# A change to a kernel

A Trainium2 kernel in raw Bass. Each change is traced through the code before it is run; then its result is given, and at the end why.

## The inputs

From the reference program:

~~~python
D_MODEL = 1024
BATCH = 1
SEQ = 128
DEPTH = 1
DEC_BATCH = 1
DEC_SEQ = 1024
PAST_LEN = 256
GRID_W = 64
MIX_WIDTH = D_MODEL
POOL_WIDTH = MIX_WIDTH // 4
POOL_WINDOWS = (2, 4, 8, 16)
N_POOL_GROUPS = len(POOL_WINDOWS)
POOL_GROUP = POOL_WIDTH // N_POOL_GROUPS
NA_WIDTH = MIX_WIDTH // 2
NA_HEAD_DIM = 64
NA_HEADS = NA_WIDTH // NA_HEAD_DIM
NA_ROWS = 8
NA_COLS = 16
Q_BLOCK = 128
DN_WIDTH = MIX_WIDTH - POOL_WIDTH - NA_WIDTH
DN_HEAD_DIM = 64
DN_HEADS = DN_WIDTH // DN_HEAD_DIM
DN_CONV = 4
DN_CHUNK = 64
N_EXPERTS = 16
N_EXPERT_GROUPS = 4
EXPERTS_PER_GROUP = N_EXPERTS // N_EXPERT_GROUPS
TOP_K = 2
D_EXPERT = 512
IN_SIZES = (POOL_WIDTH, NA_WIDTH, NA_WIDTH, NA_WIDTH, 3 * DN_WIDTH, DN_WIDTH, 2 * DN_HEADS, 2 * DN_HEADS)
IN_WIDTH = sum(IN_SIZES)
EPS = 1e-6
F32 = jnp.float32
kernel_name = 'hybrid_pool_natten_deltanet_moe_diffusion_step'
~~~

The reference program's inputs, by name, type and shape:

~~~text
x_prompt: float32 [1, 128, 1024]
x_sample: float32 [1, 1024, 1024]
cache_na_k: float32 [1, 1, 8, 256, 64]
cache_na_v: float32 [1, 1, 8, 256, 64]
state_dn: float32 [1, 1, 2, 4, 64, 64]
c: float32 [1, 1024]
c_ctx: float32 [1024]
norm1_g: float32 [1, 1024]
norm2_g: float32 [1, 1024]
w_ada: float32 [1, 1024, 6144]
b_ada: float32 [1, 6144]
w_in: float32 [1, 1024, 2832]
w_out: float32 [1, 1024, 1024]
w_pool: float32 [1, 4, 64, 64]
pool_scale: float32 [1, 256]
q_norm_g: float32 [1, 64]
k_norm_g: float32 [1, 64]
rpb: float32 [1, 8, 15, 31]
dn_conv_w: float32 [1, 4, 768]
dn_a_log: float32 [1, 2, 4]
dn_dt_bias: float32 [1, 2, 4]
dn_norm_g: float32 [1, 64]
w_router: float32 [1024, 16]
b_router: float32 [16]
w_gate: float32 [1, 16, 1024, 512]
w_up: float32 [1, 16, 1024, 512]
w_down: float32 [1, 16, 512, 1024]
~~~

## The kernel

This version passes the check below. Parts that the changes do not touch are left out, as marked.

~~~python
import concourse.bass as bass
# ... lines 2 to 7 stand in the diff
P = 128
D = 1024
KD = D // P
CTX, LAT = 128, 1024
N_TOK = CTX + LAT
# ... lines 13 to 17 left out
PAST = 256
N_EXP, GRP, TOP = 16, 4, 2
FF = 512
EPS = 1e-6
NEG = -1e30
GRID = 64
RPB_W = 31
RPB_REP = 66
RPB_ROW = RPB_REP * RPB_W
POOL_PAD = 8
POOL_CTX = POOL_PAD
POOL_LAT = POOL_CTX + CTX + POOL_PAD
POOL_ROW = POOL_LAT + LAT + POOL_PAD
CONV_CTX = 1
# ... lines 32 to 37 stand in the diff
COL_Q = COL_POOL + POOL_W
COL_K = COL_Q + NA_W
COL_V = COL_K + NA_W
COL_DN = COL_V + NA_W
COL_Z = COL_DN + 3 * DN_W
CST = {}
_at = 0
for _name, _n in (("ident", P), ("tri_f", P), ("tri_b", P), ("block", P), ("strict_f", P), ("strict_b", P),
                  ("level_f", 6 * P), ("level_b", 6 * P), ("colmask", GRID), ("before", P), ("ones", P),
                  ("grid16", 16), ("token", NT), ("over_id", OVER)):
    CST[_name] = (_at, _n)
    _at += _n
CST_W = _at
# ... lines 51 to 56 stand in the diff
        n = 1
        for x in shape:
            n *= x
        assert at + n <= s.WORDS, (at, n)
        v = arena[:, at:at + n]
        if len(shape) == 2:
            v = v.rearrange("p (a b) -> p a b", a=shape[0])
# ... lines 64 to 69 stand in the diff
    s.ident, s.tri_f, s.tri_b, s.block = cst("ident"), cst("tri_f"), cst("tri_b"), cst("block")
    s.strict_f, s.strict_b = cst("strict_f"), cst("strict_b")
    s.level_f, s.level_b = cst("level_f", 6, P), cst("level_b", 6, P)
    s.colmask, s.before, s.ones = cst("colmask"), cst("before"), cst("ones")
    s.grid16, s.token, s.over_id = cst("grid16"), cst("token"), cst("over_id")
    at = CST_W
    s.mod_a1 = view(at, KD, 2); at += 16
    s.mod_b1 = view(at, KD, 2); at += 16
    s.gain1 = view(at, KD); at += 8
    s.gain2 = view(at, KD); at += 8
# ... lines 80 to 88 left out
    s.silu = view(B, KD, 2)
    s.cond = view(B + 16, KD, 2)
    s.mod = view(B + 32, 6 * D)
    s.ada_ring = [view(B + 32 + 6 * D + i * 4096, KD, 512) for i in range(4)]
    s.b_ada = view(B + 32 + 6 * D + 4 * 4096, 6 * D)
    s.hT = view(B, KD, N_TOK)
# ... lines 95 to 100 left out
    s.w_ring = [view(37876 + 4096 * i, KD * 512) for i in range(2)]
# ... lines 102 to 123 left out
    at = 28516
# ... lines 125 to 138 left out
    at = 37876
# ... lines 140 to 153 left out
    s.w_out = view(21604, KD, D)
# ... lines 155 to 157 left out
    s.h2T = view(27648, KD, N_TOK)
# ... lines 159 to 161 left out
    s.w_router = view(41984, KD, N_EXP)
# ... lines 163 to 165 left out
    at = 52000
# ... lines 167 to 172 left out
    at = 27648
# ... lines 174 to 181 left out
        s.route[name] = view(at, N_EXP); at += N_EXP
    s.over_cmp = view(at, OVER, N_EXP)
    s.we_ring = [view(3072 + 4096 * i, 4096) for i in range(6)]
    s.hg = [view(27648 + 2048 * i, 2, D) for i in range(2)]
    s.hgT = [view(31744 + 2048 * i, KD, CAP) for i in range(2)]
# ... lines 187 to 192 stand in the diff
    s.y_hi = [view(14336 + D * i, D) for i in range(2)]
    s.y_lo = [view(16384 + D * i, D) for i in range(2)]
    s.big_a = view(37876, NT * DN_W)
    s.big_b = view(37876 + NT * DN_W, NT * DN_W)
def stage_modulation(nc, s, d):
    sem = s.sem
    loaded, exp_done = sem("small_loaded"), sem("cond_exp_done")
    ada_in = [sem(f"ada_in{i}") for i in range(4)]
    silu_done, rows_done, copied = sem("silu_done"), sem("mod_rows_done"), sem("mod_rows_copied")
    stored, turned, chain = sem("mod_rows_stored"), sem("mod_turned"), sem("mod_chain")
    w_ada = d["w_ada"][0].rearrange("(k p) n -> p k n", p=P)
    NB = 6 * D // 512
    with nc.Block() as block:
        @block.sync
        def _(sp):
            sp.dma_start(s.cst, d["consts"]).then_inc(loaded, 16)
            with nc.allow_non_contiguous_dma(reason="small vectors onto partitions"):
# ... lines 210 to 212 left out
                for h in range(2):
                    rows = slice(h * HEAD, (h + 1) * HEAD)
                    sp.dma_start(s.qgain[rows, :], d["q_norm_g"].rearrange("a b -> b a")).then_inc(loaded, 16)
                    sp.dma_start(s.kgain[rows, :], d["k_norm_g"].rearrange("a b -> b a")).then_inc(loaded, 16)
# ... lines 217 to 229 left out
        def _(act):
            act.wait_ge(loaded, 16 * 11)
            nc.scalar.activation(s.silu, s.cond, ACT.Silu).then_inc(silu_done, 1)
        @block.vector
        def _(dve):
            nc.vector.memset(s.epsc, EPS)
            for n in range(NB):
# ... lines 237 to 239 left out
                cols = slice(n * 512, (n + 1) * 512)
                nc.vector.tensor_tensor(s.mod[0:2, cols], s.bank[n % 2][0:2, :], s.b_ada[0:2, cols],
# ... lines 242 to 244 left out
            tr = s.bank[2][:, 0:32].rearrange("p (v k c) -> p v k c", v=2, k=KD)
            nc.vector.tensor_copy(s.mod_b1, tr[:, 0])
            for c in range(2):
                nc.vector.scalar_tensor_tensor(s.mod_a1[:, :, c], tr[:, 1, :, c], 1.0, s.gain1, ALU.add, ALU.mult)
        @block.tensor
        def _(pe):
            pe.wait_ge(silu_done, 1)
            for n in range(NB):
# ... lines 253 to 255 left out
                for k in range(KD):
                    mm = nc.tensor.matmul(s.bank[n % 2][0:2, :], s.silu[:, k, :], s.ada_ring[n % 4][:, k, :],
                                          start=(k == 0), stop=(k == KD - 1))
                mm.then_inc(rows_done, 1)
            pe.wait_ge(copied, NB)
            for v in range(2):
                for k in range(KD):
                    at = (v * KD + k) * 2
                    tr = nc.tensor.transpose(s.bank[2][:, at:at + 2], s.mod[0:2, v * D + k * P:v * D + (k + 1) * P],
                                             s.ident[0:2, 0:2])
            tr.then_inc(turned, 1)
def stage_norm1(nc, s, d):
    sem = s.sem
    x_in = [sem(f"x_in{i}") for i in range(NT)]
    squared, std_done, rstd_done = sem("n1_squared"), sem("n1_std_done"), sem("n1_rstd_done")
    xn_ready, turned, act_out, dve_out = sem("xn_ready"), sem("xn_turned"), sem("n1_act_out"), sem("n1_dve_out")
    def place(t):
        return [s.bank[2 * (t % 2)], s.bank[2 * (t % 2) + 1]]
    with nc.Block() as block:
        @block.sync
        def _(sp):
            for t in range(NT):
                src = d["x_prompt"][0] if t == 0 else d["x_sample"][0, (t - 1) * P:t * P, :]
                sp.dma_start(s.x_all[:, t, :], src).then_inc(x_in[t], 16)
        @block.scalar
        def _(act):
# ... lines 282 to 286 left out
            for t in range(NT):
                act.wait_ge(turned, t + 1)
                c = 0 if t == 0 else 1
                for k in range(KD // 2):
                    ps = place(t)[k // 4][:, (k % 4) * P:(k % 4 + 1) * P]
                    nc.scalar.activation(s.hT[:, k, t * P:(t + 1) * P], ps, ACT.Identity, bias=s.mod_b1[:, k, c:c + 1],
                                         scale=s.mod_a1[:, k, c:c + 1]).then_inc(act_out, 1)
        @block.vector
        def _(dve):
# ... lines 296 to 305 left out
            for t in range(NT):
# ... lines 307 to 310 left out
                for k in range(KD // 2, KD):
                    ps = place(t)[k // 4][:, (k % 4) * P:(k % 4 + 1) * P]
                    nc.vector.tensor_scalar(s.hT[:, k, t * P:(t + 1) * P], ps, s.mod_a1[:, k, c:c + 1],
                                            s.mod_b1[:, k, c:c + 1], ALU.mult, ALU.add).then_inc(dve_out, 1)
        @block.tensor
        def _(pe):
            for t in range(NT):
                pe.wait_ge(xn_ready, t + 1)
                if t >= 2:
                    pe.wait_ge(act_out, 4 * (t - 1))
                    pe.wait_ge(dve_out, 4 * (t - 1))
                for k in range(KD):
                    tr = nc.tensor.transpose(place(t)[k // 4][:, (k % 4) * P:(k % 4 + 1) * P],
                                             s.xn_ring[t % 3][:, k * P:(k + 1) * P], s.ident)
                tr.then_inc(turned, 1)
def stage_project(nc, s, d):
    sem = s.sem
# ... lines 328 to 331 left out
    product, act_out, dve_out, padded, v_stored = sem("proj_product"), sem("proj_act_out"), sem("proj_dve_out"), sem("proj_padded"), s.out_sem["v_stored"]
# ... lines 333 to 335 left out
    for g, (col, width, kind) in enumerate(groups):
# ... lines 337 to 357 left out
    with nc.Block() as block:
        @block.sync
        def _(sp):
# ... lines 361 to 365 left out
            sp.wait_ge(act_out, last_v // 2 + 1)
            sp.wait_ge(dve_out, last_v // 2 + 1)
# ... lines 368 to 371 left out
        def _(pool):
# ... lines 373 to 378 left out
            for i in range(OVER):
                pool.dma_start(d["slot_rows"][(N_EXP * CAP) + i * P:(N_EXP * CAP) + (i + 1) * P, :], s.zero_rows).then_inc(rows_zeroed, 16)
            pool.wait_ge(rows_zeroed, 16 * OVER)
        @block.scalar
        def _(act):
            for i in range(0, len(units), 2):
                act.wait_ge(product, i + 1)
                nc.scalar.copy(units[i][3], out_of(i)).then_inc(act_out, 1)
        @block.vector
        def _(dve):
            for i in range(1, len(units), 2):
                dve.wait_ge(product, i + 1)
                nc.vector.tensor_copy(units[i][3], out_of(i)).then_inc(dve_out, 1)
        @block.tensor
        def _(pe):
            for i, (g, wc, (t0, n), _) in enumerate(units):
                if i == 0 or units[i - 1][0] != g:
                    pe.wait_ge(w_loaded[g % 2], 16 * (g // 2 + 1))
                if i >= 4:
                    pe.wait_ge(act_out if i % 2 == 0 else dve_out, (i - 4) // 2 + 1)
# ... lines 399 to 406 left out
                mm.then_inc(product, 1)
def stage_heads(nc, s, d):
    sem = s.sem
    cache_in, gain_in = sem("cache_in"), sem("kgain_row_in")
    squared, summed, std_done, r_done = sem("qk_squared"), sem("qk_summed"), sem("qk_std_done"), sem("qk_r_done")
    scaled, turned, out = sem("qk_scaled"), sem("qk_turned"), sem("qk_out")
# ... lines 413 to 415 left out
    with nc.Block() as block:
        @block.sync
        def _(sp):
            for i in range(2):
                rows = slice(i * P, (i + 1) * P)
                sp.dma_start(s.kc_tm[:, i, :].rearrange("p (h d) -> p h d", h=NA_H),
                             d["cache_na_k"][0, 0, :, rows, :].rearrange("h p d -> p h d")).then_inc(cache_in, 16)
# ... lines 423 to 479 left out
    rows, kh = LAT // GRID, 8
    for i in range(rows // 2):
        first = [min(max(r - kh // 2, 0), rows - kh) for r in (2 * i, 2 * i + 1)]
# ... lines 483 to 487 left out
    sem = s.sem
    bias_in, bias_ready = [sem(f"bias_in{i}") for i in range(2)], sem("bias_ready")
    scored, biased, neg_max, weighted = sem("at_scored"), sem("at_biased"), sem("at_neg_max"), sem("at_weighted")
    turned, act_out, dve_out = sem("at_turned"), sem("at_act_out"), sem("at_dve_out")
# ... lines 492 to 657 left out
    sem = s.sem
    small_in, chain, conv_done, silu_done = sem("dn_small_in"), sem("dn_chain"), sem("conv_done"), sem("conv_silu_done")
    turned, act_out, dve_out = sem("dn_turned"), sem("dn_act_out"), sem("dn_dve_out")
# ... lines 661 to 763 left out
def stage_dn_scan(nc, s, d):
    sem = s.sem
    both = lambda name: [sem(f"{name}_{x}") for x in "fb"]
    state_in, state_out, start = sem("state_in"), s.out_sem["state_out"], sem("dn_start")
    kb_ready, kv_ready, turned, cast, kbt = both("kb_ready"), both("kv_ready"), both("sc_turned"), both("qk_cast"), both("kbt")
# ... lines 769 to 778 left out
    W = 4 * P
# ... lines 780 to 787 left out
    with nc.Block() as block:
# ... lines 789 to 836 left out
        def _(dve):
# ... lines 838 to 845 left out
            for n in range(NT):
# ... lines 847 to 887 left out
                for j in range(2):
                    for r in dirs:
                        c = chunk_order(r)[j]
                        rows, b = slice(c * HEAD, (c + 1) * HEAD), s.bank[4 * r:4 * r + 4]
                        S = (s.S_ctx if n == 0 else s.S_lat)[0:HEAD, r]
# ... lines 893 to 896 left out
                    for r in dirs:
# ... lines 898 to 900 left out
                        S = (s.S_ctx if n == 0 else s.S_lat)[0:HEAD, r]
# ... lines 902 to 910 left out
        def _(pe):
            for n in range(NT):
                for r in dirs:
# ... lines 914 to 925 left out
                    tr.then_inc(turned[r], 1)
# ... lines 927 to 929 left out
                    mm.then_inc(spread[r], 1)
                for r in dirs:
# ... lines 932 to 934 left out
                    for h in range(4):
# ... lines 936 to 938 left out
                        mm = nc.tensor.matmul(b[2][:, cols], s.skT[r][0:HEAD, cols], s.sqT[r][0:HEAD, cols], start=True, stop=True)
                    mm.then_inc(gram[r], 1)
                for m in range(1, 6):
                    for r in dirs:
                        b = s.bank[4 * r:4 * r + 4]
                        pe.wait_ge(inv_ready[r], 6 * n + m)
                        for h in range(4):
                            cols = slice(h * P, (h + 1) * P)
                            mm = nc.tensor.matmul(b[0][:, cols], s.LT[r][:, cols], s.X[r][:, cols], start=True, stop=True)
                        mm.then_inc(y_done[r], 1)
                    for r in dirs:
                        b = s.bank[4 * r:4 * r + 4]
                        pe.wait_ge(y_ready[r], 5 * n + m)
                        for h in range(4):
                            cols = slice(h * P, (h + 1) * P)
                            if m < 5:
                                nc.tensor.matmul(b[1][:, cols], s.Z[r][:, cols], s.Y[r][:, cols], start=True, stop=True)
                            mm = nc.tensor.matmul(b[2][:, cols], s.Y[r][:, cols], s.Z[r][:, cols], start=True, stop=True)
                        mm.then_inc(dxz[r], 1)
                for r in dirs:
# ... lines 959 to 961 left out
                    for h in range(4):
                        cols, hd = slice(h * P, (h + 1) * P), slice(h * HEAD, (h + 1) * HEAD)
                        nc.tensor.matmul(b[0][0:HEAD, cols], s.kg[r][:, hd], s.Z[r][:, cols], start=True, stop=True)
                        mm = nc.tensor.matmul(b[1][:, hd], s.Z[r][:, cols], s.vb[r][:, hd], start=True, stop=True)
                    mm.then_inc(wu_done[r], 1)
                for j in range(2):
                    for r in dirs:
                        c = chunk_order(r)[j]
                        rows, b = slice(c * HEAD, (c + 1) * HEAD), s.bank[4 * r:4 * r + 4]
                        S = (s.S_ctx if n == 0 else s.S_lat)[0:HEAD, r]
# ... lines 972 to 976 left out
                        for h in range(4):
                            hd = slice(h * HEAD, (h + 1) * HEAD)
                            mm = nc.tensor.matmul(b[0][rows, hd], heads(s.swT[r])[0:HEAD, h, rows], S[:, h, :], start=True, stop=True)
                        mm.then_inc(ws_done[r], 1)
                    for r in dirs:
                        c = chunk_order(r)[j]
                        rows, b = slice(c * HEAD, (c + 1) * HEAD), s.bank[4 * r:4 * r + 4]
                        S = (s.S_ctx if n == 0 else s.S_lat)[0:HEAD, r]
# ... lines 985 to 989 left out
                        for h in range(4):
# ... lines 991 to 993 left out
                            mm = nc.tensor.matmul(b[3][0:HEAD, hd], s.kd[r][rows, hd], s.vn[r][rows, hd], start=True, stop=True)
                        mm.then_inc(step_done[r], 1)
def stage_dn_finish(nc, s, d):
    sem = s.sem
# ... lines 998 to 1000 left out
    with nc.Block() as block:
# ... lines 1002 to 1005 left out
        def _(act):
            nc.scalar.activation(s.big_a, s.o_dn.rearrange("p t c -> p (t c)"), ACT.Square).then_inc(squared, 1)
            nc.scalar.activation(s.big_b.rearrange("p (t c) -> p t c", t=NT), s.zba[:, :, 0:DN_W], ACT.Silu).then_inc(z_done, 1)
# ... lines 1009 to 1025 left out
def stage_pool(nc, s, d):
    sem = s.sem
# ... lines 1028 to 1033 left out
    with nc.Block() as block:
# ... lines 1035 to 1060 left out
        def _(pe):
            pe.wait_ge(pooled, 1)
            pe.wait_ge(wp_in, 64)
            for i, (c, (at, _, n)) in enumerate(units):
                for half in range(2):
                    rows = slice(half * HEAD, (half + 1) * HEAD)
                    mm = nc.tensor.matmul(s.bank[i][rows, 0:n], s.w_pool[rows, c, :], s.pooled[rows, c, at:at + n], start=True, stop=True)
                mm.then_inc(mapped, 1)
# ... lines 1069 to 1073 left out
def stage_turn_mix(nc, s, d):
    sem = s.sem
    turned, out = sem("mix_turned"), sem("mix_out")
    with nc.Block() as block:
        @block.tensor
        def _(pe):
            for t in range(NT):
                if t >= 4:
                    pe.wait_ge(out, t - 3)
                for c in range(2):
                    tr = nc.tensor.transpose(s.bank[t % 4][:, c * P:(c + 1) * P], s.o_dn[:, t, c * P:(c + 1) * P], s.ident)
                tr.then_inc(turned, 1)
# ... lines 1086 to 1091 left out
def stage_output(nc, s, d):
    sem = s.sem
    w_in, g_in, x_in = sem("w_out_in"), sem("g1_in"), [sem(f"xr_in{i}") for i in range(2)]
    product, gated, added = sem("out_product"), sem("out_gated"), sem("out_added")
    mix = [s.o_poolT[:, c] for c in range(2)] + [s.o_naT[:, c] for c in range(4)] + [s.o_dnT[:, c] for c in range(2)]
    with nc.Block() as block:
        @block.sync
        def _(sp):
            wv = d["w_out"][0].rearrange("(k p) n -> p k n", p=P)
            for half in range(2):
                sp.dma_start(s.w_out[:, :, half * 512:(half + 1) * 512], wv[:, :, half * 512:(half + 1) * 512]).then_inc(w_in, 16)
            for c in range(2):
                sp.dma_start(s.g1_row[:, c, :], d["mod_rows"][c:c + 1, 2 * D:3 * D].to_broadcast([P, D])).then_inc(g_in, 16)
            for t in range(NT):
                if t >= 2:
                    sp.wait_ge(added, t - 1)
                src = d["x_prompt"][0] if t == 0 else d["x_sample"][0, (t - 1) * P:t * P, :]
                sp.dma_start(s.xr_ring[t % 2], src).then_inc(x_in[t % 2], 16)
        @block.tensor
        def _(pe):
            pe.wait_ge(w_in, 32)
            for t in range(NT):
                if t >= 4:
                    pe.wait_ge(gated, t - 3)
                for half in range(2):
                    for k in range(KD):
                        mm = nc.tensor.matmul(s.bank[2 * (t % 4) + half], mix[k][:, t * P:(t + 1) * P],
                                              s.w_out[:, k, half * 512:(half + 1) * 512], start=(k == 0), stop=(k == KD - 1))
                mm.then_inc(product, 1)
# ... lines 1121 to 1129 left out
def stage_norm2(nc, s, d):
    sem = s.sem
    rows_in, squared, std_done, rstd_done, chain = [sem("n2_" + n) for n in ("in", "sq", "std", "rstd", "chain")]
    a_done, h_half, h_ready, h_stored = sem("n2_a"), sem("n2_half"), sem("h2_ready"), [sem(f"h2_stored{i}") for i in range(3)]
    turned, act_out, dve_out, zeroed = sem("h2_turned"), sem("h2_act_out"), sem("h2_dve_out"), sem("slots_zeroed")
    zero_set = sem("zero_set")
    logits_done = sem("logits_done")
    with nc.Block() as block:
        @block.sync
        def _(sp):
            for c in range(2):
                sp.dma_start(s.b2_row[:, c, :], d["mod_rows"][c:c + 1, 3 * D:4 * D].to_broadcast([P, D])).then_inc(rows_in, 16)
# ... lines 1142 to 1147 stand in the diff
                sp.wait_ge(h_ready, t + 1)
                sp.dma_start(d["h2_rows"][t * P:(t + 1) * P, :], s.h2_ring[t % 3]).then_inc(h_stored[t % 3], 16)
            for i in range(3):
                sp.wait_ge(h_stored[i], 16 * NT // 3)
            sp.wait_ge(zeroed, 16)
        @block.scalar
        def _(act):
# ... lines 1155 to 1158 left out
            for t in range(NT):
                act.wait_ge(turned, t + 1)
                nc.scalar.copy(s.h2T[:, 0:4, t * P:(t + 1) * P], s.bank[2 * (t % 2)].rearrange("p (a b) -> p a b", a=4)).then_inc(act_out, 1)
        @block.vector
        def _(dve):
# ... lines 1164 to 1181 left out
            for t in range(NT):
# ... lines 1183 to 1185 left out
                nc.vector.tensor_copy(s.h2T[:, 4:8, t * P:(t + 1) * P],
                                      s.bank[2 * (t % 2) + 1].rearrange("p (a b) -> p a b", a=4)).then_inc(dve_out, 1)
        @block.tensor
        def _(pe):
            for t in range(NT):
                pe.wait_ge(h_ready, t + 1)
                if t >= 2:
                    pe.wait_ge(act_out, t - 1)
                    pe.wait_ge(dve_out, t - 1)
                for k in range(KD):
                    tr = nc.tensor.transpose(s.bank[2 * (t % 2) + k // 4][:, (k % 4) * P:(k % 4 + 1) * P],
                                             s.h2_ring[t % 3][:, k * P:(k + 1) * P], s.ident)
                tr.then_inc(turned, 1)
            pe.wait_ge(act_out, NT)
            pe.wait_ge(dve_out, NT)
            pe.wait_ge(rows_in, 96)
            for t in range(NT):
                for k in range(KD):
                    mm = nc.tensor.matmul(s.bank[4][:, t * N_EXP:(t + 1) * N_EXP], s.h2T[:, k, t * P:(t + 1) * P],
                                          s.w_router[:, k, :], start=(k == 0), stop=(k == KD - 1))
            mm.then_inc(logits_done, 1)
def stage_route(nc, s, d):
    sem = s.sem
# ... lines 1209 to 1211 left out
    with nc.Block() as block:
# ... lines 1213 to 1236 left out
        def _(dve):
# ... lines 1238 to 1280 left out
            for k in range((N_TOK - CAP + P - 1) // P):
                link(nc.vector.tensor_scalar(R["o16"], R["total"], CAP + k * P + 0.5, None, ALU.is_gt))
                tt(R["over"], R["over"], R["o16"], ALU.add)
            link(nc.vector.tensor_tensor_scan(R["cum"], s.ones[:, 0:N_EXP], R["over"], 0.0, ALU.mult, ALU.add))
            tt(R["o16"], R["cum"], R["over"], ALU.subtract)
            link(nc.vector.tensor_scalar(R["o16"], R["o16"], float(P), float((N_EXP - 1) * CAP), ALU.mult, ALU.add))
            tt(R["o16"], R["o16"], s.grid16, ALU.subtract)
            link(nc.vector.tensor_scalar(R["tmp"], R["slot"], CAP - 0.5, None, ALU.is_gt))
# ... lines 1289 to 1294 left out
            tt(R["lo"], R["lo"], R["hi"], ALU.subtract)
# ... lines 1296 to 1302 left out
            tt(R["rank"], R["weight"], R["rank"], ALU.subtract)
            link(nc.vector.tensor_reduce(s.w_lo, t16(R["rank"]), AX.X, ALU.add))
            ex = R["rank"][:, 0:OVER].rearrange("p (a b) -> p a b", b=1)
            wide = s.over_cmp
            link(nc.vector.tensor_tensor(wide, R["cum"].unsqueeze(1).to_broadcast([P, OVER, N_EXP]),
                                         s.over_id.unsqueeze(2).to_broadcast([P, OVER, N_EXP]), ALU.is_le))
            link(nc.vector.tensor_reduce(R["tmp"][:, 0:OVER], wide, AX.X, ALU.add))
# ... lines 1310 to 1443 stand in the diff
    FB = FF // P
    Wv = [s.we_ring[j].rearrange("p (k n) -> p k n", n=(FF, FF, D)[j]) for j in range(3)]
    kinds = ("w_gate", "w_up", "w_down")
    sem = s.sem
    idx_in, w_in, rows_in, turned, out = sem("fu_idx"), sem("fu_w"), sem("fu_rows"), sem("fu_turned"), sem("fu_out")
    gate_up, silu_done, hid_ready, down, y_ready, stored = [sem("fu_" + n) for n in ("gate_up", "silu", "hid", "down", "y", "stored")]
    counted = [idx_in, w_in, turned, out, gate_up, silu_done, hid_ready, down, y_ready, stored]
    with nc.If(n_over > 0):
        with nc.Fori(0, OVER) as o:
            with nc.Block() as block:
                @block.sync
                def _(sp):
                    with nc.allow_non_contiguous_dma(reason="one token number per slot"):
                        sp.dma_start(s.further_idx, d["slot_token"][bass.ds(first + o * P, P), :]).then_inc(idx_in, 16)
                    e = sp.value_load(s.over_table[0:1, bass.ds(o, 1)], min_val=0, max_val=N_EXP - 1)
                    for j, kind in enumerate(kinds):
                        src = d[kind][0].rearrange("e (k p) n -> p (e k) n", p=P)
                        k = src.shape[1] // N_EXP
                        sp.dma_start(Wv[j], src[:, bass.ds(e * k, k), :]).then_inc(w_in, 16)
                    sp.wait_ge(y_ready, 4)
                    sp.dma_start(d["slot_rows"][bass.ds(first + o * P, P), :], s.y_ring[0]).then_inc(stored, 16)
                    sp.wait_ge(stored, 16)
                @block.gpsimd
                def _(pool):
                    pool.wait_ge(idx_in, 16)
                    nc.gpsimd.indirect_dma_start(out=s.hg[0][:, 0, :], out_offset=None, in_=d["h2_rows"],
# ... lines 1470 to 1472 left out
                def _(pe):
                    pe.wait_ge(rows_in, o * 16 + 16)
                    for k in range(KD):
                        tr = nc.tensor.transpose(s.bank[k // 4][:, (k % 4) * P:(k % 4 + 1) * P], s.hg[0][:, 0, k * P:(k + 1) * P], s.ident)
                    tr.then_inc(turned, 1)
                    pe.wait_ge(out, 2)
                    pe.wait_ge(w_in, 48)
                    for f in range(FB):
                        for j in range(2):
                            for k in range(KD):
                                mm = nc.tensor.matmul(s.bank[2 + f][:, j * P:(j + 1) * P], Wv[j][:, k, f * P:(f + 1) * P],
                                                      s.hgT[0][:, k, 0:P], start=(k == 0), stop=(k == KD - 1))
                        mm.then_inc(gate_up, 1)
                    pe.wait_ge(hid_ready, FB)
                    for half in range(2):
                        for f in range(FB):
                            mm = nc.tensor.matmul(s.bank[6 + half], s.hid[0][:, f, 0:P], Wv[2][:, f, half * 512:(half + 1) * 512],
                                                  start=(f == 0), stop=(f == FB - 1))
                    mm.then_inc(down, 1)
                @block.scalar
                def _(act):
                    act.wait_ge(turned, 1)
                    for half in range(2):
                        nc.scalar.copy(s.hgT[0][:, 4 * half:4 * half + 4, 0:P], s.bank[half].rearrange("p (a b) -> p a b", a=4)).then_inc(out, 1)
                    for f in range(FB):
                        act.wait_ge(gate_up, f + 1)
                        nc.scalar.activation(s.further_gate[:, f, :], s.bank[2 + f][:, 0:P], ACT.Silu).then_inc(silu_done, 1)
                @block.vector
                def _(dve):
                    for f in range(FB):
                        dve.wait_ge(silu_done, f + 1)
                        nc.vector.tensor_tensor(s.hid[0][:, f, 0:P], s.further_gate[:, f, :], s.bank[2 + f][:, P:2 * P], ALU.mult).then_inc(hid_ready, 1)
                    dve.wait_ge(down, 1)
                    for half in range(2):
                        nc.vector.tensor_copy(s.y_ring[0][:, half * 512:(half + 1) * 512], s.bank[6 + half]).then_inc(y_ready, 2)
# ... lines 1508 to 1511 left out
def stage_combine(nc, s, d):
    sem = s.sem
    g_in, in_hi, in_lo = sem("g2_in"), [sem(f"y_hi{i}") for i in range(2)], [sem(f"y_lo{i}") for i in range(2)]
    chain, ready, stored = sem("cb_chain"), sem("y_ready"), s.out_sem["y_out"]
    with nc.Block() as block:
        @block.sync
        def _(sp):
            for c in range(2):
                sp.dma_start(s.g2_row[:, c, :], d["mod_rows"][c:c + 1, 5 * D:6 * D].to_broadcast([P, D])).then_inc(g_in, 16)
            for t in range(NT):
                sp.wait_ge(ready, t + 1)
                dst = d["out_y_prompt"][0] if t == 0 else d["out_y_sample"][0, (t - 1) * P:t * P, :]
                sp.dma_start(dst, s.x1[:, t, :]).then_inc(stored, 16)
# ... lines 1525 to 1549 left out
def constants():
# ... lines 1551 to 1553 left out
    out = {
# ... lines 1555 to 1562 left out
        "grid16": np.tile(np.arange(16) * CAP, (P, 1)),
# ... lines 1564 to 1578 left out
def pool_counts():
    import numpy as np
    out = np.ones((P, 2, POOL_ROW), np.float32)
    for g, win in enumerate((2, 4, 8, 16)):
        for at, n in ((POOL_CTX, CTX), (POOL_LAT, LAT)):
# ... lines 1584 to 1590 left out
IN_SHAPES = {
    "x_prompt": (1, CTX, D), "x_sample": (1, LAT, D), "cache_na_k": (1, 1, NA_H, PAST, HEAD),
    "cache_na_v": (1, 1, NA_H, PAST, HEAD), "state_dn": (1, 1, 2, DN_H, HEAD, HEAD), "c": (1, D), "c_ctx": (D,),
    "norm1_g": (1, D), "norm2_g": (1, D), "w_ada": (1, D, 6 * D), "b_ada": (1, 6 * D), "w_in": (1, D, IN_W),
    "w_out": (1, D, D), "w_pool": (1, 4, HEAD, HEAD), "pool_scale": (1, POOL_W), "q_norm_g": (1, HEAD),
    "k_norm_g": (1, HEAD), "dn_conv_w": (1, 4, 3 * DN_W), "dn_a_log": (1, 2, DN_H), "dn_dt_bias": (1, 2, DN_H),
    "dn_norm_g": (1, HEAD), "w_router": (D, N_EXP), "b_router": (N_EXP,), "w_gate": (1, N_EXP, D, FF),
    "w_up": (1, N_EXP, D, FF), "w_down": (1, N_EXP, FF, D),
}
def declare(nc, inputs):
# ... lines 1601 to 1606 left out
    for name, a in own.items():
        a = np.ascontiguousarray(a)
        arrays[f"in_{name}"] = a
        d[name] = nc.dram_tensor(f"in_{name}", a.shape, F32, kind="ExternalInput").ap()
    outs = [("out_y_prompt", (1, CTX, D)), ("out_y_sample", (1, LAT, D)), ("out_k", (1, 1, NA_H, CTX, HEAD)),
            ("out_v", (1, 1, NA_H, CTX, HEAD)), ("out_state", (1, 1, 2, DN_H, HEAD, HEAD))]
    for name, shape in outs:
        d[name] = nc.dram_tensor(name, shape, F32, kind="ExternalOutput").ap()
    d["rpb_rows"] = nc.dram_tensor("rpb_rows", (NA_H * 15, RPB_ROW), F32).ap()
    d["mod_rows"] = nc.dram_tensor("mod_rows", (2, 6 * D), F32).ap()
    d["h2_rows"] = nc.dram_tensor("h2_rows", (N_TOK, D), F32).ap()
    d["slot_token"] = nc.dram_tensor("slot_token", (SLOTS, 1), U32).ap()
# ... lines 1619 to 1624 stand in the diff
    s.bank = [psum[:, 512 * i:512 * (i + 1)] for i in range(8)]
    s.pair = [psum[:, 1024 * i:1024 * (i + 1)] for i in range(4)]
    return arrays, d, [n for n, _ in outs], s
def run_stage(nc, s, d, stage):
    held = []
    def sem(name):
        held.append(nc.alloc_semaphore(name))
        return held[-1]
    s.sem = sem
# ... lines 1634 to 1645 left out
~~~

## The check

Each version is built for the chip and then run in the instruction-level simulator with its race detector on. The run must end, and the outputs must be finite and agree with the reference within bounds. A version can fail by a data race, a semaphore race, a deadlock, NaN or inf, wrong values, a read of memory that it has not written, or a refusal by the build. The simulator fills memory that was never written with NaN and refuses most reads of bytes that still belong to an earlier tile.

## Change 1, to the kernel above

~~~diff
--- before.py
+++ after.py
@@ -2,6 +2,7 @@
 from concourse import mybir
 F32 = mybir.dt.float32
 U32 = mybir.dt.uint32
+F32R = mybir.dt.float32r
 ALU = mybir.AluOpType
 ACT = mybir.ActivationFunctionType
 AX = mybir.AxisListType
@@ -32,6 +33,8 @@
 CONV_LAT = CONV_CTX + CTX + 2 + 1
 CONV_ROW = CONV_LAT + LAT + 2
 CAP = 256
+UNITS = 6
+UNIT_X, UNIT_H = 7, 6
 OVER = (2 * N_TOK - 2 * CAP) // P
 SLOTS = N_EXP * CAP + OVER * P
 COL_POOL = 0
@@ -51,6 +54,7 @@
 class Store:
     pass
 def views(nc, s):
+    base = (nc.sbuf_base + 31) // 32 * 32
     arena = nc.alloc_sbuf_tensor("arena", [P, s.WORDS], F32)
     s.arena = arena
     def view(at, *shape):
@@ -64,6 +68,12 @@
         elif len(shape) == 3:
             v = v.rearrange("p (a b c) -> p a b c", a=shape[0], b=shape[1])
         return v
+    def parts(name, at, *shape):
+        n = 1
+        for x in shape:
+            n *= x
+        v = nc.alloc_sbuf_tensor_at(name, [P, n], F32R, offset=base + 4 * at)[:, :]
+        return v.rearrange("p (a b) -> p a b", a=shape[0]) if len(shape) == 2 else v
     s.view = view
     s.cst = view(0, CST_W)
     cst = lambda name, *shape: view(CST[name][0], *(shape or (CST[name][1],)))
@@ -187,6 +197,16 @@
     s.hid = [view(35840 + 1024 * i, 4, CAP) for i in range(2)]
     s.sg = [view(37888 + 256 * i, CAP) for i in range(2)]
     s.y_ring = [view(38400 + 1024 * i, D) for i in range(3)]
+    s.unit_x = [view(3072 + 2048 * i, 2048) for i in range(UNIT_X)]
+    s.unit_low = [parts(f"unit_low{i}", 3072 + 2048 * i, 2048) for i in range(UNIT_X)]
+    s.unit_high = [parts(f"unit_high{i}", 17408 + 2048 * i, 2048) for i in range(UNIT_H)]
+    s.hg_rows = view(29696, 2, D)
+    s.hgT_high = parts("hgT_high", 31744, KD, CAP)
+    s.hgT_low = parts("hgT_low", 33792, KD, CAP)
+    s.hid_high = parts("hid_high", 35840, 4, CAP)
+    s.hid_low = parts("hid_low", 36864, 4, CAP)
+    s.hid_whole = [view(38400 + 256 * i, CAP) for i in range(2)]
+    s.y_rows = [view(38912 + 1024 * i, D) for i in range(3)]
     s.further_gate = view(41472, 4, P)
     s.further_idx = view(41984, 1).bitcast(U32)
     s.g2_row = view(12288, 2, D)
@@ -1142,6 +1162,8 @@
                 sp.dma_start(s.a2_row[:, c, :], d["mod_rows"][c:c + 1, 4 * D:5 * D].to_broadcast([P, D])).then_inc(rows_in, 16)
             sp.dma_start(s.n2_row, d["norm2_g"].to_broadcast([P, D])).then_inc(rows_in, 16)
             sp.dma_start(s.w_router, d["w_router"].rearrange("(k p) e -> p k e", p=P)).then_inc(rows_in, 16)
+            for j in range(UNIT_X):
+                load_unit(sp, s, d, j)
             sp.wait_ge(zero_set, 1)
             sp.dma_start(d["slot_token"].rearrange("(p a) b -> p (a b)", p=P), s.zero_slots).then_inc(zeroed, 16)
             for t in range(NT):
@@ -1310,134 +1332,204 @@
             link(nc.vector.tensor_scalar(R["tmp"][:, 0:OVER], R["tmp"][:, 0:OVER], float(N_EXP - 1), None, ALU.min))
             nc.vector.tensor_copy(s.over_table[:, 0:OVER], R["tmp"][:, 0:OVER])
             nc.vector.tensor_copy(s.over_table[:, OVER:OVER + 1], R["cum"][:, N_EXP - 1:N_EXP])
+def unit_source(d, j):
+    e, half = j // UNITS, (j % UNITS) // 2 % 2
+    kind = ("w_gate", "w_up", "w_gate", "w_up", "w_down", "w_down")[j % UNITS]
+    if kind == "w_down":
+        half = j % 2
+    src = d[kind][0, e].rearrange("(k p) n -> p k n", p=P)
+    k = src.shape[1] // 2
+    return src[:, half * k:(half + 1) * k, :]
+def load_unit(sp, s, d, j):
+    src = unit_source(d, j)
+    sp.dma_start(s.unit_x[j % UNIT_X].rearrange("p (k n) -> p k n", n=src.shape[2]), src).then_inc(s.unit_in[j % UNIT_X], 16)
 def stage_experts(nc, s, d):
     sem = s.sem
-    w_in = [sem(f"we_in{i}") for i in range(6)]
-    gathered, turned, act_out, dve_out = [sem(f"gathered{i}") for i in range(2)], sem("hg_turned"), sem("hg_act_out"), sem("hg_dve_out")
-    gate_up, silu_done, hid_ready, down_done = sem("gate_up"), sem("hid_silu"), sem("hid_ready"), sem("down_done")
+    high_done, low_done, first_half = sem("unit_high"), sem("unit_low"), sem("first_half")
+    gathered, turned, rows_high, rows_low = sem("gathered"), sem("hg_turned"), sem("rows_high"), sem("rows_low")
+    gate_up, silu_done, hid_done = sem("gate_up"), sem("hid_silu"), sem("hid_done")
+    hid_high, hid_low, down_done = sem("hid_high"), sem("hid_low"), sem("down_done")
     y_act, y_dve, y_stored = sem("y_act"), sem("y_dve"), [sem(f"y_stored{i}") for i in range(3)]
-    kinds = ("w_gate", "w_up", "w_down")
-    FB = FF // P
-    def place(e, j):
-        return (3 * e + j) % 6
+    FB, KH = FF // P, KD // 2
+    N_UNITS = UNITS * N_EXP
+    def high(j, n):
+        return s.unit_high[j % UNIT_H].rearrange("p (k n) -> p k n", n=n)
+    def low(j, n):
+        return s.unit_low[j % UNIT_X].rearrange("p (k n) -> p k n", n=n)
+    def multiplied(eng, j):
+        e, k = j // UNITS, j % UNITS
+        if k < 2:
+            eng.wait_ge(first_half, e + 1)
+        elif k < 4:
+            eng.wait_ge(gate_up, FB * (e + 1))
+        else:
+            eng.wait_ge(down_done, 2 * (e + 1))
     with nc.Block() as block:
         @block.sync
         def _(sp):
-            for e in range(N_EXP):
-                for j, kind in enumerate(kinds):
-                    if e >= 2:
-                        if kind == "w_down":
-                            sp.wait_ge(down_done, 2 * (e - 1))
-                        else:
-                            sp.wait_ge(gate_up, FB * (e - 1))
-                    src = d[kind][0, e].rearrange("(k p) n -> p k n", p=P)
-                    dst = s.we_ring[place(e, j)].rearrange("p (k n) -> p k n", n=src.shape[2])
-                    sp.dma_start(dst, src).then_inc(w_in[place(e, j)], 16)
+            for j in range(UNIT_X, N_UNITS):
+                multiplied(sp, j - UNIT_X)
+                load_unit(sp, s, d, j)
         @block.gpsimd
         def _(pool):
             for e in range(N_EXP):
-                if e >= 2:
-                    pool.wait_ge(turned, 2 * (e - 1))
+                if e >= 1:
+                    pool.wait_ge(turned, 2 * e)
                 for i in range(2):
-                    nc.gpsimd.indirect_dma_start(out=s.hg[e % 2][:, i, :], out_offset=None, in_=d["h2_rows"],
+                    nc.gpsimd.indirect_dma_start(out=s.hg_rows[:, i, :], out_offset=None, in_=d["h2_rows"],
                                                  in_offset=bass.IndirectOffsetOnAxis(ap=s.slot_idx[:, 2 * e + i:2 * e + i + 1], axis=0)
-                                                 ).then_inc(gathered[e % 2], 16)
+                                                 ).then_inc(gathered, 16)
         @block.scalar
         def _(act):
+            def split(j):
+                if j >= N_UNITS:
+                    return
+                act.wait_ge(s.unit_in[j % UNIT_X], 16 * (j // UNIT_X + 1))
+                if j >= UNIT_H:
+                    multiplied(act, j - UNIT_H)
+                nc.scalar.copy(s.unit_high[j % UNIT_H], s.unit_x[j % UNIT_X]).then_inc(high_done, 1)
             def turned_out(e):
                 for i in range(2):
                     act.wait_ge(turned, 2 * e + i + 1)
-                    if e >= 2:
-                        act.wait_ge(gate_up, FB * (e - 1))
-                    nc.scalar.copy(s.hgT[e % 2][:, 0:4, i * P:(i + 1) * P], s.bank[0].rearrange("p (a b) -> p a b", a=4)).then_inc(act_out, 1)
+                    for b in range(2):
+                        nc.scalar.copy(s.hgT_high[:, 4 * b:4 * b + 4, i * P:(i + 1) * P],
+                                       s.bank[2 * i + b].rearrange("p (a b) -> p a b", a=4)).then_inc(rows_high, 1)
+            def hid_split(u):
+                act.wait_ge(hid_done, u + 1)
+                nc.scalar.copy(s.hid_high[:, u % FB, :], s.hid_whole[u % 2]).then_inc(hid_high, 1)
+            split(0)
+            split(1)
             turned_out(0)
             for e in range(N_EXP):
+                for j in range(2, UNITS):
+                    split(UNITS * e + j)
                 for f in range(FB):
                     u = FB * e + f
                     act.wait_ge(gate_up, u + 1)
                     if u >= 2:
-                        act.wait_ge(hid_ready, u - 1)
-                    nc.scalar.activation(s.sg[u % 2], s.bank[2 + u % 2][:, 0:CAP], ACT.Silu).then_inc(silu_done, 1)
+                        act.wait_ge(hid_done, u - 1)
+                    nc.scalar.activation(s.sg[u % 2], s.bank[4 + f][:, 0:CAP], ACT.Silu).then_inc(silu_done, 1)
+                    if f >= 1:
+                        hid_split(u - 1)
+                hid_split(FB * e + FB - 1)
                 if e + 1 < N_EXP:
                     turned_out(e + 1)
+                split(UNITS * (e + 1))
+                split(UNITS * (e + 1) + 1)
                 for i in range(2):
                     v = 2 * e + i
                     act.wait_ge(down_done, v + 1)
                     if v >= 3:
                         act.wait_ge(y_stored[v % 3], 16 * (v // 3))
-                    nc.scalar.copy(s.y_ring[v % 3][:, 0:512], s.bank[4 + 2 * i]).then_inc(y_act, 1)
+                    nc.scalar.copy(s.y_rows[v % 3][:, 0:512], s.bank[2 * i]).then_inc(y_act, 1)
                     act.wait_ge(y_act, v + 1)
                     act.wait_ge(y_dve, v + 1)
-                    act.dma_start(d["slot_rows"][v * P:(v + 1) * P, :], s.y_ring[v % 3]).then_inc(y_stored[v % 3], 16)
+                    act.dma_start(d["slot_rows"][v * P:(v + 1) * P, :], s.y_rows[v % 3]).then_inc(y_stored[v % 3], 16)
             for i in range(3):
                 act.wait_ge(y_stored[i], 16 * len(range(i, 2 * N_EXP, 3)))
         @block.vector
         def _(dve):
+            def split(j):
+                if j >= N_UNITS:
+                    return
+                dve.wait_ge(high_done, j + 1)
+                nc.vector.tensor_tensor(s.unit_low[j % UNIT_X], s.unit_x[j % UNIT_X], s.unit_high[j % UNIT_H].bitcast(F32), ALU.subtract).then_inc(low_done, 1)
             def turned_out(e):
                 for i in range(2):
-                    dve.wait_ge(turned, 2 * e + i + 1)
-                    if e >= 2:
-                        dve.wait_ge(gate_up, FB * (e - 1))
-                    nc.vector.tensor_copy(s.hgT[e % 2][:, 4:8, i * P:(i + 1) * P], s.bank[1].rearrange("p (a b) -> p a b", a=4)).then_inc(dve_out, 1)
+                    for b in range(2):
+                        dve.wait_ge(rows_high, 4 * e + 2 * i + b + 1)
+                        cols = slice(i * P, (i + 1) * P)
+                        nc.vector.tensor_tensor(s.hgT_low[:, 4 * b:4 * b + 4, cols], s.bank[2 * i + b].rearrange("p (a b) -> p a b", a=4),
+                                                s.hgT_high[:, 4 * b:4 * b + 4, cols].bitcast(F32), ALU.subtract).then_inc(rows_low, 1)
+            def hid_split(u):
+                dve.wait_ge(hid_high, u + 1)
+                nc.vector.tensor_tensor(s.hid_low[:, u % FB, :], s.hid_whole[u % 2], s.hid_high[:, u % FB, :].bitcast(F32),
+                                        ALU.subtract).then_inc(hid_low, 1)
+            split(0)
+            split(1)
             turned_out(0)
             for e in range(N_EXP):
+                for j in range(2, UNITS):
+                    split(UNITS * e + j)
                 for f in range(FB):
                     u = FB * e + f
                     dve.wait_ge(silu_done, u + 1)
-                    if e >= 2 and f == 0:
-                        dve.wait_ge(down_done, 2 * (e - 1))
-                    nc.vector.tensor_tensor(s.hid[e % 2][:, f, :], s.sg[u % 2], s.bank[2 + u % 2][:, CAP:2 * CAP], ALU.mult).then_inc(hid_ready, 1)
+                    if u >= 2:
+                        dve.wait_ge(hid_low, u - 1)
+                    nc.vector.tensor_tensor(s.hid_whole[u % 2], s.sg[u % 2], s.bank[4 + f][:, CAP:2 * CAP], ALU.mult).then_inc(hid_done, 1)
+                    if f >= 1:
+                        hid_split(u - 1)
+                hid_split(FB * e + FB - 1)
                 if e + 1 < N_EXP:
                     turned_out(e + 1)
+                split(UNITS * (e + 1))
+                split(UNITS * (e + 1) + 1)
                 for i in range(2):
                     v = 2 * e + i
                     dve.wait_ge(down_done, v + 1)
                     if v >= 3:
                         dve.wait_ge(y_stored[v % 3], 16 * (v // 3))
-                    nc.vector.tensor_copy(s.y_ring[v % 3][:, 512:1024], s.bank[5 + 2 * i]).then_inc(y_dve, 1)
+                    nc.vector.tensor_copy(s.y_rows[v % 3][:, 512:1024], s.bank[2 * i + 1]).then_inc(y_dve, 1)
         @block.tensor
         def _(pe):
+            def three(out, w, x, first, last):
+                nc.tensor.matmul(out, w[0], x[0], start=first, stop=False)
+                nc.tensor.matmul(out, w[0], x[1], start=False, stop=False)
+                return nc.tensor.matmul(out, w[1], x[0], start=False, stop=last)
             def turn(e):
+                pe.wait_ge(gathered, 32 * (e + 1))
                 for i in range(2):
-                    v = 2 * e + i
-                    if i == 0:
-                        pe.wait_ge(gathered[e % 2], 32 * (e // 2 + 1))
-                    if v >= 1:
-                        pe.wait_ge(act_out, v)
-                        pe.wait_ge(dve_out, v)
+                    if e >= 1:
+                        pe.wait_ge(y_act, 2 * (e - 1) + i + 1)
+                        pe.wait_ge(y_dve, 2 * (e - 1) + i + 1)
                     for k in range(KD):
-                        tr = nc.tensor.transpose(s.bank[k // 4][:, (k % 4) * P:(k % 4 + 1) * P], s.hg[e % 2][:, i, k * P:(k + 1) * P], s.ident)
+                        tr = nc.tensor.transpose(s.bank[2 * i + k // 4][:, (k % 4) * P:(k % 4 + 1) * P],
+                                                 s.hg_rows[:, i, k * P:(k + 1) * P], s.ident)
                     tr.then_inc(turned, 1)
+            def gate_up_half(e, h):
+                j = UNITS * e + 2 * h
+                pe.wait_ge(low_done, j + 2)
+                order = [(k, f) for k in range(KH) for f in range(FB)] if h == 0 else [(k, f) for f in range(FB) for k in range(KH)]
+                for k, f in order:
+                    for w in range(2):
+                        cols = slice(f * P, (f + 1) * P)
+                        kk = h * KH + k
+                        mm = three(s.bank[4 + f][:, w * CAP:(w + 1) * CAP], (high(j + w, FF)[:, k, cols], low(j + w, FF)[:, k, cols]),
+                                   (s.hgT_high[:, kk, :], s.hgT_low[:, kk, :]), (kk, w) == (0, 0), (kk, w) == (KD - 1, 1))
+                    if h == 1 and k == KH - 1:
+                        mm.then_inc(gate_up, 1)
+                if h == 0:
+                    mm.then_inc(first_half, 1)
+            def down(e):
+                j = UNITS * e + 4
+                pe.wait_ge(low_done, j + 2)
+                for i in range(2):
+                    rows = slice(i * P, (i + 1) * P)
+                    if e + 1 < N_EXP:
+                        pe.wait_ge(rows_low, 4 * (e + 1) + 2 * (i + 1))
+                    elif e >= 1:
+                        pe.wait_ge(y_act, 2 * (e - 1) + i + 1)
+                        pe.wait_ge(y_dve, 2 * (e - 1) + i + 1)
+                    for f in range(FB):
+                        if i == 0:
+                            pe.wait_ge(hid_high, FB * e + f + 1)
+                            pe.wait_ge(hid_low, FB * e + f + 1)
+                        for half in range(2):
+                            cols = slice(half * 512, (half + 1) * 512)
+                            mm = three(s.bank[2 * i + half], (s.hid_high[:, f, rows], s.hid_low[:, f, rows]),
+                                       (high(j + f // 2, D)[:, f % 2, cols], low(j + f // 2, D)[:, f % 2, cols]), f == 0, f == FB - 1)
+                    mm.then_inc(down_done, 1)
             turn(0)
             for e in range(N_EXP):
-                pe.wait_ge(act_out, 2 * e + 2)
-                pe.wait_ge(dve_out, 2 * e + 2)
-                W = [s.we_ring[place(e, j)].rearrange("p (k n) -> p k n", n=(FF, FF, D)[j]) for j in range(3)]
-                for j in range(2):
-                    pe.wait_ge(w_in[place(e, j)], 16 * (e // 2 + 1))
-                for f in range(FB):
-                    u = FB * e + f
-                    if u >= 2:
-                        pe.wait_ge(hid_ready, u - 1)
-                    for j in range(2):
-                        for k in range(KD):
-                            mm = nc.tensor.matmul(s.bank[2 + u % 2][:, j * CAP:(j + 1) * CAP], W[j][:, k, f * P:(f + 1) * P],
-                                                  s.hgT[e % 2][:, k, :], start=(k == 0), stop=(k == KD - 1))
-                    mm.then_inc(gate_up, 1)
+                pe.wait_ge(rows_high, 4 * (e + 1))
+                pe.wait_ge(rows_low, 4 * (e + 1))
+                if e >= 1:
+                    pe.wait_ge(hid_done, FB * e)
+                gate_up_half(e, 0)
+                gate_up_half(e, 1)
                 if e + 1 < N_EXP:
                     turn(e + 1)
-                pe.wait_ge(w_in[place(e, 2)], 16 * (e // 2 + 1))
-                pe.wait_ge(hid_ready, FB * (e + 1))
-                for i in range(2):
-                    v = 2 * e + i
-                    if e >= 1:
-                        pe.wait_ge(y_act, v - 1)
-                        pe.wait_ge(y_dve, v - 1)
-                    for half in range(2):
-                        for f in range(FB):
-                            mm = nc.tensor.matmul(s.bank[4 + 2 * i + half], s.hid[e % 2][:, f, i * P:(i + 1) * P],
-                                                  W[2][:, f, half * 512:(half + 1) * 512], start=(f == 0), stop=(f == FB - 1))
-                    mm.then_inc(down_done, 1)
+                down(e)
 def stage_further(nc, s, d):
     n_over = nc.values_load(s.over_table[0:1, OVER:OVER + 1], min_val=0, max_val=OVER)
     first = N_EXP * CAP
@@ -1619,6 +1711,7 @@
     d["slot_rows"] = nc.dram_tensor("slot_rows", (SLOTS, D), F32).ap()
     s = Store()
     s.out_sem = {name: nc.alloc_semaphore(name) for name in ("v_stored", "kn_stored", "state_out", "y_out")}
+    s.unit_in = [nc.alloc_semaphore(f"unit_in{i}") for i in range(UNIT_X)]
     s.WORDS = 53120
     views(nc, s)
     psum = nc.alloc_psum_tensor("psum", [P, 8 * 512], F32)
~~~

### Trace

1. The diff, hunk by hunk.
 - `F32R`, `UNITS = 6`, `UNIT_X, UNIT_H = 7, 6` are new constants.
 - `views` records `base` and gains `parts`, which lays F32R tensors over the arena at `base + 4 * at`.
 - New views: `unit_x`/`unit_low` at words 3072 to 17408, `unit_high` to 29696, `hg_rows` to 31744, `hgT_high`, `hgT_low`, `hid_high`, `hid_low`, `hid_whole`, and `y_rows` to 41984.
 - `stage_norm2`: the sync queue issues seven unit loads on `unit_in[0..6]`.
 - `unit_source` and `load_unit` are new; each expert has six half-matrix units.
 - `stage_experts` is rewritten. Each fp32 operand is split into high and low parts, with three matmuls per product. Banks 0 to 3 serve both the transposes and the down product; banks 4 to 7 serve gate and up.
 - `declare` allocates `s.unit_in`.

2. Sizes. Each `unit_x` slot holds 2048 words. A `w_gate` half is 4 × 512 = 2048, and a `w_down` half is 2 × 1024 = 2048. The high ring ends at 17408 + 6·2048 = 29696, where `hg_rows` begins. `hgT_high` is 8·256 = 2048, so it ends at 33792; `hgT_low` ends at 35840; the two `hid` parts end at 36864 and 37888. `y_rows` ends at 38912 + 3072 = 41984, below `WORDS = 53120`. These ranges fit.

3. Do the early loads in `stage_norm2` land on live bytes? They cover words 3072 to 17408. Printed norm2 views such as `h2T` (27648) and `w_router` (41984) are outside. The views in the omitted lines near 155 to 172 cannot be checked, so this stays unresolved.

4. Can a unit be overwritten too early? `sp` for j = 7 runs `multiplied(sp, 0)`: e = 0, k = 0, `first_half` ≥ 1, which follows the matmuls on units 0 and 1. For j = 11 it tests unit 4: `down_done` ≥ 2. The last, j = 95, tests unit 88: e = 14, k = 4, `down_done` ≥ 30. The high ring has the matching `multiplied(act, j - UNIT_H)`. The low part is written in place after `high_done`, so ACT has finished reading `unit_x`. Each reuse has a wait on its readers.

5. PSUM flags for gate and up. Bank 4 + f holds two 256-column halves. `start` is set only for `(kk, w) == (0, 0)`, on the first of the three matmuls. The Trainium skill's page "PSUM — Partial Sum Buffer" says this clears the bits of the whole bank over the written quadrants, so the w = 1 columns are overwritten by their first matmul and then accumulated. That is the permitted disjoint-column form, with no later `start` inside the group. In `down`, each bank has one 512-column group, starting at f = 0.

6. First trips on PE. `turn(0)` waits `gathered` ≥ 32 and, as e = 0, nothing else. It transposes into banks 0, 1, then 2, 3, raising `turned` to 2. ACT has done `split(0)`, `split(1)` and copies four blocks, so `rows_high` = 4; DVE subtracts four times, so `rows_low` = 4. PE passes `pe.wait_ge(rows_high, 4 * (e + 1))` and its partner. `gate_up_half(0, 0)` needs `low_done` ≥ 2, which is met; `first_half` becomes 1. ACT and DVE then split units 2 to 5, none needing a matmul, as j < 6. `gate_up_half(0, 1)` needs `low_done` ≥ 4; `gate_up` reaches 4.

7. PE's next call is `turn(e + 1)` with e = 0, that is `turn(1)`. Inside it e is 1, so `if e >= 1:` holds. For i = 0 the waits are `pe.wait_ge(y_act, 2 * (e - 1) + i + 1)` = `y_act` ≥ 1, and likewise `y_dve` ≥ 1. Who raises `y_act` to 1? The only increment is `nc.scalar.copy(s.y_rows[v % 3][:, 0:512], s.bank[2 * i]).then_inc(y_act, 1)`. For v = 0 it stands behind `act.wait_ge(down_done, v + 1)`, `down_done` ≥ 1.

8. Who raises `down_done`? Only `mm.then_inc(down_done, 1)` inside `down(e)`. PE calls `down(0)` after `turn(1)` in the same instruction stream, and PE is still blocked in `turn(1)`. So PE waits for `y_act`, ACT for `down_done`, and `down_done` for PE.

9. Can ACT reach the copy another way? Before it, ACT finishes the four silu steps and `hid_split(3)`, all fed by `gate_up` = 4, then calls `turned_out(1)`, whose first wait is `turned` ≥ 3. `turned` is 2 and its third increment is the last transpose of `turn(1)`, i = 0, again behind the blocked wait. ACT therefore stops even before `down_done`. DVE stops in its own `turned_out(1)` at `rows_high` ≥ 5, which ACT must produce. `y_dve` cannot rise either: it also sits behind `down_done` ≥ 1.

10. Could an earlier count supply the value? Both semaphores are allocated within this stage and start with no increment from expert 0's transposes. In `turn(1)` the count asked for is that of expert 0's own output copy. A previous user's copy would be expert −1, which does not exist. For a middle trip, `turn(6)` called at e = 5 asks for `y_act` ≥ 11, while only outputs 0 to 9 (ten copies) can be finished before `down(5)`. The count is one expert ahead on every trip.

11. Is the mirror wait in `down` consistent? `down(0)` asks `rows_low` ≥ 4·1 + 2 = 6 for i = 0, so expert 1's rows must leave banks 0 and 1 before `down(0)` fills them. This confirms that the stream order places `turn(e + 1)` before `down(e)`; the output of `down(e)` cannot also precede it.

12. Remaining places. The pool waits `turned` ≥ 2 before gathering expert 1, which is met, so `gathered` reaches 64. The sync queue continues to unit 10, then waits on `down_done`, blocked too. Writing F32R from ACT and DVE and using it as matmul operands is a plausible build question, but the Trainium skill does not say that it is refused.

13. Weighing. The cycle among PE, ACT and DVE at expert 0 holds on every schedule and needs no unseen line. The unseen norm2 views and the F32R rules are only possible earlier failures. The forecast is a hang at the first `turn(1)`.

Verdict before the run: it deadlocks (chance of passing: 3 in 100).

### Result

The version deadlocked.

~~~text
DeadlockException: Deadlock detected!
simulate(): machine quiescent with 21 timeline(s) still parked — deadlock:
  core 0 I-10472: parked on SemWait { wait: SyncWait { sync_type: semaphore, id: 123, ant_name: Some("down_done"), wait_mode: sem_ge_imm, wait_value: Some(2), wait_reg: None }, receive_overhead_ns: 0 }
  core 0 I-10658: parked on SemWait { wait: SyncWait { sync_type: semaphore, id: 115, ant_name: Some("hg_turned"), wait_mode: sem_ge_imm, wait_value: Some(4), wait_reg: None }, receive_overhead_ns: 8 }
  core 0 I-10793: parked on SemWait { wait: SyncWait { sync_type: semaphore, id: 115, ant_name: Some("hg_turned"), wait_mode: sem_ge_imm, wait_value: Some(3), wait_reg: None }, receive_overhead_ns: 8 }
  core 0 I-11685: parked on SemWait { wait: SyncWait { sync_type: semaphore, id: 116, ant_name: Some("rows_high"), wait_mode: sem_ge_imm, wait_value: Some(5), wait_reg: None }, receive_overhead_ns: 7 }
[cut]
~~~

## Trying a fix

Steps 7 to 9 found it: ACT's `hg_turned` 3 and DVE's `rows_high` 5 are `turned_out(1)`; `down_done` 2 is the sync queue, `hg_turned` 4 the pool. PE's line is cut. `turn(e)` must wait for expert e − 2's copies, the last outputs in its banks.

~~~diff
--- before.py
+++ after.py
@@ -1480,7 +1480,7 @@
                 pe.wait_ge(gathered, 32 * (e + 1))
                 for i in range(2):
-                    if e >= 1:
-                        pe.wait_ge(y_act, 2 * (e - 1) + i + 1)
-                        pe.wait_ge(y_dve, 2 * (e - 1) + i + 1)
+                    if e >= 2:
+                        pe.wait_ge(y_act, 2 * (e - 2) + i + 1)
+                        pe.wait_ge(y_dve, 2 * (e - 2) + i + 1)
                     for k in range(KD):
                         tr = nc.tensor.transpose(s.bank[2 * i + k // 4][:, (k % 4) * P:(k % 4 + 1) * P],
~~~

`turn(1)` needs no output copy, since the `rows_low` wait already frees the banks of `turn(0)`. `turn(6)` now asks for `y_act` ≥ 9, which expert 4 supplies before `down(5)`. The last `down` keeps its count, because no `turn` precedes it. Ring counts close for later experts. The values of the split products were hidden by the hang and remain the risk. Chance of passing: 85 in 100.

The patched version passed the check.

The run confirms that the stage now ends and that the outputs agree with the reference; the patched version was not run on a chip. The patch cures the fault and gives up no part of the change, and the printed lines show no second place to mend. The forecast's "because no `turn` precedes it" holds only within the last trip: `turn(15)` runs before `down(14)`, and so before `down(15)`.

## Why change 1 failed

The rule comes from the code's stream order: a wait may not need work that stands later in its own engine's stream. Before the change, the transposes had banks 0 and 1 and the down product banks 4 to 7, so the output-copy waits stood in the down loop, after `turn(e + 1)`. A chip would hang too: the Trainium skill's page on debugging hangs lists unsatisfiable semaphore waits as a kernel-level cause. No chip run is shown.

The trace in hindsight. The forecast was right. Step 7 decided it, by counting `turn(1)` against the copy of expert 0, and step 8 by placing `down(0)` later in the same stream.

Step 8 is false in "ACT for `down_done`": ACT stops earlier, in `turned_out(1)`, on `hg_turned` ≥ 3, as step 9 then states.

The counts of step 10, ten copies before `down(5)` against the 11 asked, and of step 12, 64 for `gathered`, hold.

Step 3 rested on left-out views. The patched version leaves the early loads untouched and passed, so the check found no clash there. The run also shows that the build did not refuse the F32R operands of step 12.

To carry over. When a change reuses PSUM banks for two phases and issues the next trip's first phase before the current trip's second, count each bank-free wait against that issue order, and check that its increment does not depend on work later in the waiting engine's own stream.
